# A change to a kernel

A Trainium2 kernel in raw Bass. Each change is traced through the code before it is run; then its result is given, and at the end why.

## The inputs

From the reference program:

~~~python
D_MODEL = 2048
BATCH = 1
SEQ = 256
DEPTH = 2
SB_HEADS = 8
SB_HEAD_DIM = 128
SB_WIDTH = SB_HEADS * SB_HEAD_DIM
QUERY_BLOCK = 128
SSM_WIDTH = D_MODEL // 4
SSM_GROUP = 16
SSM_GROUPS = SSM_WIDTH // SSM_GROUP
SSM_STATE = 64
SCAN_CHUNK = 128
DT_MIN = 1e-3
DT_MAX = 1e-1
MEM_TOKENS = 256
MEM_HEADS = 4
MEM_HEAD_DIM = 128
MEM_WIDTH = MEM_HEADS * MEM_HEAD_DIM
N_BRANCHES = 3
IN_WIDTH = 3 * SB_WIDTH + SSM_WIDTH + MEM_WIDTH + N_BRANCHES * D_MODEL
D_FF = ((8 * D_MODEL + 3 * 256 - 1) // (3 * 256)) * 256
DN_ALPHA = (2 * DEPTH) ** 0.25
DN_BETA = (8 * DEPTH) ** -0.25
LN_EPS = 1e-5
kernel_name = "hybrid_sb_s5_mem_deepnorm"
~~~

The reference program's inputs, by name, type and shape:

~~~text
x: float32 [1, 256, 2048]
mem: float32 [1, 256, 2048]
w_in: float32 [2, 2048, 10240]
b_in: float32 [2, 10240]
sb_w_out: float32 [2, 1024, 2048]
ssm_lambda_re: float32 [2, 32, 64]
ssm_lambda_im: float32 [2, 32, 64]
ssm_log_dt: float32 [2, 32]
ssm_b_re: float32 [2, 32, 64, 16]
ssm_b_im: float32 [2, 32, 64, 16]
ssm_c_re: float32 [2, 32, 16, 64]
ssm_c_im: float32 [2, 32, 16, 64]
ssm_d: float32 [2, 512]
ssm_w_glu: float32 [2, 512, 1024]
ssm_w_out: float32 [2, 512, 2048]
mem_w_kv: float32 [2, 2048, 1024]
mem_w_out: float32 [2, 512, 2048]
w_o: float32 [2, 2048, 2048]
ln1_g: float32 [2, 2048]
ln1_b: float32 [2, 2048]
ffn_w_gate_up: float32 [2, 2048, 11264]
ffn_w_down: float32 [2, 5632, 2048]
ln2_g: float32 [2, 2048]
ln2_b: float32 [2, 2048]
~~~

## The kernel

This version passes the check below. Parts that the changes do not touch are left out, as marked.

~~~python
from contextlib import ExitStack
import numpy as np
import concourse.bass as bass
from concourse import mybir
F32 = mybir.dt.float32
F32R = mybir.dt.float32r
BF16 = mybir.dt.bfloat16
I32 = mybir.dt.int32
ACT = mybir.ActivationFunctionType
ALU = mybir.AluOpType
AX_X = mybir.AxisListType.X
P = 128
# ... lines 13 to 15 left out
KD = D // P
DEPTH = 2
HEADS = 8
SBW = HEADS * P
SSMW = 512
GROUPS = 32
STATE = 64
GC = 16
# ... lines 24 to 27 left out
ALPHA = float((2 * DEPTH) ** 0.25)
# ... lines 29 to 54 left out
CH_ALL = DEPTH * CH_LAYER
# ... lines 56 to 71 left out
    before = PHASES[ORDER[ORDER.index(ph) - 1]][1]
# ... lines 73 to 87 left out
def trunk(nc, x, mem, w_in, b_in, sb_w_out, lam_re_d, lam_im_d, log_dt_d, b_re_d, b_im_d, c_re_d,
# ... lines 89 to 91 left out
    with ctx:
        def sb(name, shape, dt=F32, stack=ctx):
            return stack.enter_context(nc.sbuf_tensor(name, shape, dt))
        def sem(name):
            return ctx.enter_context(nc.semaphore(name))
        memT_save = nc.dram_tensor("memT_save", (P, KD * 2 * T), F32, kind="Internal").ap()
        tab_save = nc.dram_tensor("tab_save", (DEPTH * 4, P, 4 * P), F32, kind="Internal").ap()
# ... lines 99 to 101 left out
        xs = sb("xs", [P, KD, 2 * T], F32R)
# ... lines 103 to 114 left out
        b_nat = sb("b_nat", [P, 2, 32, GC], stack=region)
        b_bar = sb("b_bar", [P, 4, 32, GC], stack=region)
        c_nat = sb("c_nat", [P, 2, 8, STATE], stack=region)
# ... lines 118 to 121 left out
        stage = sb("stage", [P, 5, 4 * P], stack=region)
# ... lines 123 to 157 left out
        sc = sb("sc", [P, 24, 32], stack=region)
# ... lines 159 to 188 left out
        qb_s = sb("qb_s", [P, DEPTH, HEADS])
# ... lines 190 to 204 left out
        bank = [banks[:, b, :] for b in range(8)]
        BU, Z, S, VO, Y = (bank[2], bank[3], bank[4], bank[6]), bank[4], bank[5], bank[6], bank[7]
        U_BANK = ((6, 7, 4, 5), (4, 5, 6, 7))
        raw_full = [sem(f"raw_full{s}") for s in range(RAWS)]
        hi_ready, lo_ready, half_done = sem("hi_ready"), sem("lo_ready"), sem("half_done")
        first_out, tile_out, rows_out = sem("first_out"), sem("tile_out"), sem("rows_out")
        odd_step, dt_step, c_out = sem("odd_step"), sem("dt_step"), sem("c_out")
        ssm_T, ssm_out = sem("ssm_T"), sem("ssm_out")
        x_in, mem_in = [sem(f"x_in{q}") for q in range(4)], [sem(f"mem_in{q}") for q in range(2)]
        par_in, ssm_in = sem("par_in"), sem("ssm_in")
        masks, consts = sem("masks"), sem("consts")
        par_T, par_out = sem("par_T"), sem("par_out")
        init_T, init_hi, init_lo = sem("init_T"), sem("init_hi"), sem("init_lo")
        setup = sem("setup")
        tab_T, tab_out = sem("tab_T"), sem("tab_out")
        tab_saved = [sem(f"tab_saved{q}") for q in range(5)]
# ... lines 221 to 228 stand in the diff
                                                        sem("tri_done"), sem("w_ready"))
        vt_done, v_copied, attn_done = sem("vt_done"), sem("v_copied"), sem("attn_done")
        s_done, sm_step, p_exp = sem("s_done"), sem("sm_step"), sem("p_exp")
        pt_done, pt_copied, o_hi, o_lo = sem("pt_done"), sem("pt_copied"), sem("o_hi"), sem("o_lo")
        glu_th, glu_m, glu_hi, glu_lo = sem("glu_th"), sem("glu_m"), sem("glu_hi"), sem("glu_lo")
        gate_th, merge_step, merge_hi, merge_lo = (sem("gate_th"), sem("merge_step"), sem("merge_hi"),
                                                   sem("merge_lo"))
        stats_done, ln_step, norm_done, ln_T = sem("stats_done"), sem("ln_step"), sem("norm_done"), sem("ln_T")
        ln_T_first = sem("ln_T_first")
        aff_dve, aff_act, xs_hi, xs_lo = sem("aff_dve"), sem("aff_act"), sem("xs_hi"), sem("xs_lo")
        norm_act, sum_tail = sem("norm_act"), sem("sum_tail")
        gbh_in, resid_step, resid_done = sem("gbh_in"), sem("resid_step"), sem("resid_done")
        ffn_th, ffn_step, ffn_hi, ffn_lo = sem("ffn_th"), sem("ffn_step"), sem("ffn_hi"), sem("ffn_lo")
        gb_in, stored = sem("gb_in"), sem("stored")
        dve_affine, diag_ready = sem("dve_affine"), sem("diag_ready")
        pe_affine, act_affine = sem("pe_affine"), sem("act_affine")
# ... lines 245 to 261 left out
        def V(k):
            return sc[:, k, :]
# ... lines 264 to 298 left out
        def _(sp):
            for j, d in enumerate((lam_re_d, lam_im_d)):
                sp.dma_start(ssm_nat[0:GROUPS, j, :], d.rearrange("l (j g) p -> (l j) (g p)", g=2)
                              ).then_inc(ssm_in, 16)
            sp.dma_start(dt_nat[0:GROUPS, :], log_dt_d.rearrange("l (j g) -> (l j) g", g=2)).then_inc(ssm_in, 16)
            def load_x(q):
                sp.dma_start(rows[:, :, 512 * q:512 * q + 512],
                             x.rearrange("b (m p) d -> p (b m) d", p=P)[:, :, 512 * q:512 * q + 512]).then_inc(x_in[q], 16)
            def load_mem(q):
                sp.dma_start(mem_rows[:, :, 1024 * q:1024 * q + 1024],
                             mem.rearrange("b (m p) d -> p (b m) d", p=P)[:, :, 1024 * q:1024 * q + 1024]
                             ).then_inc(mem_in[q], 16)
            def load(ph, l, i, c, pieces):
                g = chunk_no(ph, l, i, c)
                if ph != "U" or l:
                    sp.wait_ge(lo_ready, g * 2 + (HALF_CREDIT + 2 - 2 * reuse_distance(ph, c)))
                slot = PHASES[ph][1][c]
                for dst, src in pieces(raw[:, slot, :]):
                    sp.dma_start(dst, src).then_inc(raw_full[slot], 16)
            def columns(w, col):
                return lambda r: [(r.rearrange("p (k n) -> p k n", n=P),
                                   w.rearrange("(k p) n -> p k n", p=P)[:, :, bass.ds(col, P)])]
            def two_columns(a, b, k0, ks=8):
                def pieces(r):
                    rr = r.rearrange("p (k n) -> p k n", n=256)
                    return [(rr[:, :, j * P:(j + 1) * P],
                             w.rearrange("(k p) n -> p k n", p=P)[:, k0:k0 + ks, col:col + P])
                            for j, (w, col) in enumerate((a, b))]
                return pieces
            def b_columns(d, l, j0, j1):
                return d[l].rearrange("(j g) p c -> (g p) j c", g=2)[:, j0:j1]
            def c_columns(d, l, q0, q1):
                return d[l].rearrange("(q g) c p -> (g c) q p", g=8)[:, q0:q1]
            def load_ssm_first():
                for j, d in enumerate((b_re_d, b_im_d)):
# ... lines 334 to 346 stand in the diff
                of_x = (w, 3 * SBW), (w, 3 * SBW + SSMW)
                if l == 0:
                    load_x(0)
                    for h in range(2):
                        for dst, src in two_columns(*of_x, 4 * h, 4)(raw[:, 0, h * HALF:(h + 1) * HALF]):
                            sp.dma_start(dst, src).then_inc((u_first, raw_full[0])[h], 16)
                    for q in range(1, 4):
                        load_x(q)
                    load("U", 0, 0, 1, two_columns(*of_x, 8))
                    for h in range(2):
                        load_mem(h)
                        load("U", 0, 0, 2 + h, two_columns(*of_mem, 8 * h))
                    load_ssm_first()
                else:
                    for c in range(4):
                        load("U", l, 0, c, two_columns(*(of_x if c > 1 else of_mem), 8 * (c % 2)))
                def branch_turn(ph, i, t, first=False):
                    cols = [(w, t * 256), (w, t * 256 + SBW), (w, t * 256 + 2 * SBW),
                            (w, t * 256 + P), (w, t * 256 + SBW + P), (w, t * 256 + 2 * SBW + P)]
                    if ph == "BR":
                        cols += [(w_mem, (t + 1) * P), (w_mem, (t + (MEMW // P + 1)) * P),
# ... lines 368 to 375 stand in the diff
                    branch_turn("BR", i, i)
                branch_turn("BL", 0, 3)
                def load_gate(ph, i, col, b, c):
                    load(ph, l, i, c, columns(w_in[l], (col + (3 * SBW + SSMW + MEMW + b * D) // P) * P))
                def load_glu(c, two):
                    gv = w_glu[l].rearrange("(k p) (ab t n) -> t p k ab n", p=P, ab=2, n=P)
                    def pieces(r):
                        rr = r.rearrange("p (t k ab n) -> p t k ab n", t=2, k=4, ab=2)
                        return [(rr[:, t, :, ab], gv[2 * two + t][:, :, ab]) for t in range(2) for ab in range(2)]
                    load("GLU", l, 0, c, pieces)
                def load_branches(ph, i, col, c):
                    def pieces(r):
                        rr = r.rearrange("p (k n) -> p k n", n=P)
                        at, got = 0, []
                        for w in (sb_w_out[l], ssm_w_out[l], mem_w_out[l]):
                            v = w.rearrange("(k p) n -> p k n", p=P)
# ... lines 392 to 401 left out
                with sp.Fori(0, 15) as i:
# ... lines 403 to 412 left out
                def load_norm(v, part):
                    sp.wait_ge(resid_done, 4 * v + 2 * part)
                    for j, gb in enumerate(((ln1_g, ln1_b), (ln2_g, ln2_b))[v % 2]):
                        sp.dma_start(gbh[:, j, :], bass.AP(tensor=gb[v // 2].tensor,
                                                           offset=gb[v // 2].offset + 1024 * part,
                                                           ap=[[0, P], [1, 1024]])).then_inc(gbh_in, 16)
                if l:
                    sp.wait_ge(glu_lo, 4 * l + 4)
                    load_norm(2 * l - 1, 0)
                for i in range(2):
                    for c in range(8):
# ... lines 424 to 427 left out
                        load("WO", l, i, c, block_rows(w_o[l], slice(2 * c, 2 * c + 2), 1024 * i))
                def ffn_loads(i, first=False):
# ... lines 430 to 432 left out
                    if first:
# ... lines 434 to 438 left out
                with sp.Fori(1, 10) as i:
                    ffn_loads(i)
                ffn_loads(10)
            sp.wait_ge(lo_ready, 2 * CH_ALL + HALF_CREDIT)
            for j, v in enumerate((ln2_g[DEPTH - 1], ln2_b[DEPTH - 1])):
                sp.dma_start(raw[:, j, :], bass.AP(tensor=v.tensor, offset=v.offset, ap=[[0, P], [1, D]])
                             ).then_inc(gb_in, 16)
            def store_copied(j):
                m, c, _ = PE_PIECES[j]
                sp.wait_ge(act_affine, j + 1)
                sp.dma_start(out[0, m * P:(m + 1) * P, 512 * c:512 * c + 512], piece(rows, m, c)).then_inc(stored, 16)
            def store_formed(j):
                m, c = DVE_PIECES[j]
                sp.wait_ge(dve_affine, len(PE_PIECES) + 2 * j + 2)
                sp.dma_start(out[0, m * P:(m + 1) * P, 512 * c:512 * c + 512], piece(rows, m, c)).then_inc(stored, 16)
# ... lines 454 to 458 left out
            sp.wait_ge(stored, 16 * TT * 4)
        @block.gpsimd
        def _(pool):
# ... lines 462 to 473 left out
            link, ts, tt, stt, exp, count = chain(pool, setup, 0)
            pool.wait_ge(ssm_in, 48)
            link(pool.tensor_copy(ssm_nat[0:GROUPS, 2, :].rearrange("p (g s) -> p g s", g=2),
                                  dt_nat[0:GROUPS, :].rearrange("p (g s) -> p g s", s=1)
                                  .broadcast_to([GROUPS, 2, STATE])))
            link(pool.memset(b_blk[:].rearrange("p a q c -> p (a q c)"), 0.0))
            pool.wait_ge(dt_step, ANGLE_STEPS)
            def early(ins):
                count[0] += 1
                ins.then_inc(setup, 1)
                pool.wait_ge(setup, count[0] - 1)
# ... lines 485 to 517 left out
            ett(V(14), V(12), V(13), ALU.subtract)
# ... lines 519 to 536 left out
            ett(V(12), V(16), V(0), ALU.mult)
            ett(V(9), V(9), V(20), ALU.mult)
            tt(V(10), V(12), V(11), ALU.subtract)
            tt(V(10), V(10), V(20), ALU.mult)
            assert count[0] == F_STEPS, count
            pool.wait_ge(par_out, 2)
            for l in range(DEPTH):
                ts(qb_s[:, l, :], par[:, l, 0:HEADS], SCALE)
            for k in range(8):
                re, im = powers[:, k, :], powers[:, 8 + k, :]
                if k == 7:
                    ts(powers[:, 16 + k, :], im, -1.0)
                    break
                ets(V(21), re, 2.0, ALU.mult)
                ett(V(4), re, re, ALU.mult)
                ett(powers[:, 9 + k, :], V(21), im, ALU.mult)
                ett(V(5), im, im, ALU.mult)
# ... lines 554 to 570 stand in the diff
                    pool.wait_ge(memT_saved, 16)
                with pool.Fori(0, 16) as i:
                    n = i + 16 * l
                    pool.wait_ge(merge_step, n * 5 + 10)
                    pool.tensor_copy(mT[:, bass.ds(i, 1), 0:T], acc[:]).then_inc(merge_hi, 1)
                    pool.wait_ge(merge_hi, n + 1)
                    pool.tensor_tensor(mT[:, bass.ds(i, 1), T:2 * T], acc[:], mT[:, bass.ds(i, 1), 0:T].bitcast(F32),
                                       ALU.subtract).then_inc(merge_lo, 1)
                gh = chunk_no("FF", l, 0, 0) * 2 + 1
                ff_first = hl_slot("FF", 0, 1)
                pool.wait_ge(hi_ready, gh + 1)
                pool.wait_ge(lo_ready, gh + HALF_CREDIT)
                pool.tensor_tensor(lo[:, ff_first, :], raw[:, PHASES["FF"][1][0], HALF:2 * HALF],
                                   hi[:, ff_first, :].bitcast(F32), ALU.subtract).then_inc(lo_ready, 1)
        @block.scalar
        def _(act):
            def hi_half(ph, l, i, c, h, whole=True):
# ... lines 588 to 621 left out
            for l in range(DEPTH):
# ... lines 623 to 628 left out
            def early_half(j):
                if j < 8:
                    if j == 0:
                        act.wait_ge(u_first, 32)
# ... lines 633 to 641 left out
                act.wait_ge(half_done, chunk_no("BR", l, 0, 0) * 2 + (h + 1))
                act.activation(hi[:, hl_slot("BR", 0, h), :], raw[:, slot, h * HALF:(h + 1) * HALF], ACT.Copy
                               ).then_inc(hi_ready, 1)
            for k in range(2 * KD):
                dst = xs if k < KD else mT
                act.wait_ge(init_T, k + 1)
                act.activation(dst[:, k % KD, 0:T], bank[k % 4][:, 0:T], ACT.Copy).then_inc(init_hi, 1)
                for j in INIT_SPLITS.get(k, ()):
                    early_half(j)
                if k == 13:
                    act.wait_ge(par_T, 1)
                    act.activation(par[:, 0:2, 0:116],
                                   bank[7][:, 0:2 * P].rearrange("p (a c) -> p a c", a=2)[:, :, 0:116], ACT.Copy
                                   ).then_inc(par_out, 1)
                    act.activation(par[:, 2, 0:64], bank[7][:, 2 * P:2 * P + 64], ACT.Copy).then_inc(par_out, 1)
            def c_blocks(q0, q1):
                act.wait_ge(odd_step, 4)
# ... lines 659 to 665 stand in the diff
                        act.activation(c_blk[:, r, q0:q1, 64 * g2:64 * g2 + 64], c_nat[:, r, q0:q1], ACT.Identity,
                                       bias=0.0, scale=odd[:, which:which + 1]).then_inc(c_out, 1)
            def b_blocks(j0, j1):
                act.wait_ge(setup, 2)
# ... lines 670 to 676 stand in the diff
                        act.activation(v[:, j0:j1, GC * g2:GC * g2 + GC], b_bar[64 * g2:64 * g2 + 64, 2 * r, j0:j1],
                                       ACT.Copy).then_inc(blk_out, 1)
            c_blocks(0, 1)
            act.wait_ge(init_lo, 2 * KD)
            act.dma_start(memT_save, mT[:].rearrange("p k t -> p (k t)").bitcast(F32)).then_inc(memT_saved, 16)
            def load_tables(n, a, full):
                act.dma_start(tab[:, 2 * a:2 * a + 2].rearrange("p a c -> p (a c)"),
                              tab_save.rearrange("q p c -> p q c")[:, bass.ds(n, 1), 2 * a * P:(2 * a + 2) * P]
                              ).then_inc(full, 16)
            def norm(l, which):
                v = 2 * l + which
                ph, i, c = ("U", 0, 0) if which else ("FF", 0, 0)
                def centre(q):
                    y = rows[:, 1, CENTRES[q]:CENTRES[q + 1]]
                    if q == 0:
                        act.wait_ge(ln_step, LN_STEPS * (v + 1))
# ... lines 693 to 700 left out
                def hi_first():
                    g, b = norm_cols(l, which, 0)
                    act.wait_ge(ln_T_first, l + 1)
                    act.activation(xs[:, 0, 0:T], bank[6][:, 0:T], ACT.Identity, bias=b, scale=g).then_inc(xs_hi, 1)
                def hi_part(k):
# ... lines 706 to 709 left out
                    act.activation(xs[:, k, 0:T], xf[:, k % 4, :], ACT.Copy).then_inc(xs_hi, 1)
# ... lines 711 to 727 left out
                        centre(2 + k // 2)
                    if k in (10, 14) and not which:
                        hi_half("FF", l, 0, 2, (k - 10) // 4)
                    if which:
                        for j in NORM_SPLITS.get(k, ()):
                            if j < 8:
                                hi_half("U", l + 1, 0, j // 2, j % 2)
                            else:
                                branch_half(l + 1, j % 2)
            for l in range(DEPTH):
                for k, col in enumerate((None, None, bias_col(l, 24), bias_col(l, 28))):
                    first_half("U", l, 0, k, bank[U_BANK[l][k]], done("U", l, 0, 1 if l and k < 2 else 3), col)
                    if l == 0 and k == 1:
                        b_blocks(0, 4)
                def table(q):
                    act.wait_ge(tab_T, q + 1)
# ... lines 744 to 750 stand in the diff
                    act.wait_ge(tab_out, q + 1)
                    act.dma_start(tab_save[q], stage[:, s, :]).then_inc(tab_saved[s], 16)
                def branch_turn(ph, i, turn, first=False):
                    n = turn + 4 * l
                    last = ph == "BL"
                    def split(c):
                        split_next(ph, l, i, c)
                    def tile(c, bias_tile=None, scale=1.0, bias=None):
                        if bias is None and bias_tile is not None:
                            bias = bias_col(l, bias_tile)
                        first_half(ph, l, i, c, bank[c % 2], done(ph, l, i, c), bias, scale)
                    def copy_bu(j):
                        act.wait_ge(bu_done, n * 4 + (j + 1))
                        act.wait_ge(y_done, n * 4 + (j + 1))
                        act.activation(scan[:, j],
                                       BU[j][:, :].rearrange("p (r t) -> p r t", r=2), ACT.Copy
# ... lines 767 to 786 left out
                        act.activation(dst, src[:, T:2 * T], ACT.Copy).then_inc(o_hi, 1)
                    split(0)
                    if first:
                        table(0)
                    else:
                        act.wait_ge(y_done, n * 4 + 4)
                        load_tables(n, 1, tab_c_full)
                    copy_bu(0)
                    copy_bu(1)
                    if first:
                        act.wait_ge(setup, F_STEPS + DEPTH)
                    tile(0, scale=SCALE, bias=qb_s[:, l, bass.ds(turn * 2, 1)])
                    split(1)
                    copy_bu(2)
                    copy_bu(3)
                    act.wait_ge(gelu_step, n * 5 + 4)
# ... lines 803 to 809 stand in the diff
                    for t in range(TT):
                        act.wait_ge(sm_step, n * 5 + 7)
                        act.wait_ge(pt_done, n + 1)
                        act.activation(prob[:, t, :], S[:, t * T:(t + 1) * T], ACT.Exp, bias=sm[:, 2 + t:3 + t],
                                       scale=SCALE, accum_out=sm[:, 4 + t:5 + t]).then_inc(p_exp, 1)
# ... lines 815 to 846 stand in the diff
                    if first:
                        for q in range(5):
                            act.wait_ge(tab_saved[q], 32 if q < 2 else 16)
                        act.wait_ge(bu_done, n * 4 + 4)
                        load_tables(n + 1, 0, tab_b_full)
                    out_hi(0, VO, sbT[:, bass.ds(turn * 2, 1), 0:T])
                    copy_v(1, S, vm_s, 2)
                    tile(5, turn * 2 + 17)
                    softplus(1)
                    if last:
                        split_next("GLU", l, 0, 0)
                        out_hi(1, S, mmT[:, bass.ds(turn, 1), 0:T])
                        first_half("GLU", l, 0, 0, bank[0], done("GLU", l, 0, 0), bias_col(l, 32))
                        split_next("GLU", l, 0, 1)
                        weights(1)
                        copy_v(2, VO, v_s, 4)
                        first_half("GLU", l, 0, 1, bank[1], done("GLU", l, 0, 1), bias_col(l, 48))
# ... lines 864 to 934 left out
                last_l = l == DEPTH - 1
# ... lines 936 to 939 left out
                def ffn_turn(i, first, last):
                    n = i + 11 * l
                    for c in range(12):
# ... lines 943 to 948 left out
                        elif not (first and c < 2):
# ... lines 950 to 969 left out
            act.wait_ge(ln_step, LN_STEPS * 2 * DEPTH - 1)
            for m in range(TT):
                act.activation(diag[:, m, :], ident[:], ACT.Copy, scale=rv[:, 1, m:m + 1]).then_inc(diag_ready, 1)
            for j, (m, c, b) in enumerate(PE_PIECES):
# ... lines 974 to 979 left out
        def _(dve):
# ... lines 981 to 996 left out
            def lo_half(slot, s, h, gh):
                dve.wait_ge(hi_ready, gh + 1)
                dve.tensor_tensor(lo[:, s, :], raw[:, slot, h * HALF:(h + 1) * HALF], hi[:, s, :].bitcast(F32),
                                  ALU.subtract).then_inc(lo_ready, 1)
# ... lines 1001 to 1010 left out
            link, ts, tt, stt, exp, count = chain(dve, dt_step, 1)
            dve.wait_ge(ssm_T, 1)
            dve.tensor_copy(sc[:, 0:3, :], bank[7][:, 0:96].rearrange("p (a c) -> p a c", a=3)).then_inc(ssm_out, 1)
# ... lines 1014 to 1020 left out
            def angle():
# ... lines 1022 to 1027 left out
                assert count[0] == ANGLE_STEPS, count
# ... lines 1029 to 1035 left out
            f_re = sc[:, 9:10, 0:4].rearrange("p a j -> p j a").broadcast_to([P, 4, GC])
            f_im = sc[:, 10:11, 0:4].rearrange("p a j -> p j a").broadcast_to([P, 4, GC])
            def bar(dst, a, b, op):
                dve.tensor_tensor(b_bar[:, dst, 0:4], a, b, op).then_inc(bar_first, 1)
            for k in range(2 * KD):
                dst = xs if k < KD else mT
                dve.wait_ge(init_hi, k + 1)
                dve.tensor_tensor(dst[:, k % KD, T:2 * T], bank[k % 4][:, 0:T],
                                  dst[:, k % KD, 0:T].bitcast(F32), ALU.subtract).then_inc(init_lo, 1)
# ... lines 1045 to 1048 left out
                if k == 7:
                    exp(8, 6, 22, 23)
                    assert count[0] == DT_STEPS, count
            dve.wait_ge(setup, F_STEPS)
            dve.wait_ge(bc_first, 16 * 4)
            bar(0, b_nat[:, 0, 0:4], f_re, ALU.mult)
            bar(1, b_nat[:, 1, 0:4], f_im, ALU.mult)
            bar(2, b_nat[:, 1, 0:4], f_re, ALU.mult)
            bar(3, b_nat[:, 0, 0:4], f_im, ALU.mult)
            dve.wait_ge(bar_first, 4)
            bar(0, b_bar[:, 0, 0:4], b_bar[:, 1, 0:4], ALU.subtract)
            bar(2, b_bar[:, 2, 0:4], b_bar[:, 3, 0:4], ALU.add)
            def weight_half(l, j):
                lo_half(PHASES["U"][1][j // 2], j % HLS, j % 2, chunk_no("U", l, 0, 0) * 2 + j)
            def norm(l, which):
# ... lines 1064 to 1070 left out
                if which and l < DEPTH - 1:
# ... lines 1072 to 1087 left out
                if v == 2 * DEPTH - 1:
                    def scaled(m, c):
                        y = piece(rows, m, c)
                        dve.scalar_tensor_tensor(out=y, in0=y, scalar=mv[:, m, 0:1], in1=piece(raw, 0, c),
                                                 op0=ALU.subtract, op1=ALU.mult).then_inc(dve_affine, 1)
                    dve.wait_ge(gb_in, 32)
                    for j, (m, c, _) in enumerate(PE_PIECES):
                        scaled(m, c)
                    for j, (m, c) in enumerate(DVE_PIECES):
# ... lines 1097 to 1107 left out
                def centre(q):
                    y = rows[:, 0, CENTRES[q]:CENTRES[q + 1]]
                    dve.tensor_scalar(y, y, mv[:, 0, 0:1], rv[:, 1, 0:1], ALU.subtract, ALU.mult).then_inc(norm_done, 1)
# ... lines 1111 to 1117 left out
                def lo_part(k):
# ... lines 1119 to 1121 left out
                    dve.tensor_tensor(xs[:, k, T:2 * T], xf[:, k % 4, :], xs[:, k, 0:T].bitcast(F32), ALU.subtract
# ... lines 1123 to 1160 left out
            def residual(v, q):
# ... lines 1162 to 1165 left out
                dve.scalar_tensor_tensor(out=y, in0=y, scalar=ALPHA,
                                         in1=gbh[:, 0:1, c:c + 512].broadcast_to([P, TT, 512]), op0=ALU.mult,
                                         op1=ALU.mult).then_inc(resid_step, 1)
                dve.wait_ge(resid_step, 4 * v + q + 1)
                dve.scalar_tensor_tensor(out=y, in0=gbh[:, 1:2, c:c + 512].broadcast_to([P, TT, 512]), scalar=ALPHA,
# ... lines 1171 to 1182 left out
            def row_stats(m, n, count, before):
                dve.wait_ge(rows_out, before + 1)
                for j in range(count):
# ... lines 1186 to 1195 left out
            for l in range(DEPTH):
# ... lines 1197 to 1201 left out
                for k, dst in enumerate((vm_f, km_f, u_f, qm_f)):
# ... lines 1203 to 1205 left out
                def branch_turn(ph, i, turn, first=False):
# ... lines 1207 to 1212 left out
                    def scan_states(pair, first, last_):
                        def steps(e):
                            X = scan[:, 2 * pair + e]
                            def at_times(start, stride, count):
                                return X[:, :, start:start + stride * (count - 1) + 1:stride]
# ... lines 1218 to 1228 left out
                        if first == 0:
                            dve.wait_ge(bu_copied, n * 4 + (2 * pair + 4))
                        for q in range(first, last_):
# ... lines 1232 to 1251 left out
                    def out_lo(k, src, dst, hi_part):
                        dve.wait_ge(o_hi, n * 3 + (k + 1))
                        dve.tensor_tensor(dst, src[:, T:2 * T], hi_part.bitcast(F32), ALU.subtract).then_inc(o_lo, 1)
                    def part_of(t, k, lo_side):
                        return t[:, bass.ds(k, 1), T:2 * T] if lo_side else t[:, bass.ds(k, 1), 0:T]
                    def gelu():
# ... lines 1258 to 1271 left out
                        dve.scalar_tensor_tensor(out=part_of(gT, turn, 1), in0=gel_t[:], scalar=0.5,
                                                 in1=part_of(gT, turn, 0).bitcast(F32), op0=ALU.mult,
                                                 op1=ALU.subtract).then_inc(gelu_step, 1)
                    split(0)
                    if first:
# ... lines 1277 to 1375 left out
                def glu_low(t):
                    dve.wait_ge(glu_hi, 4 * l + t + 1)
                    dve.scalar_tensor_tensor(out=ssmT[:, t, T:2 * T], in0=glu_pair(t)[0], scalar=0.5,
                                             in1=ssmT[:, t, 0:T].bitcast(F32), op0=ALU.mult,
                                             op1=ALU.subtract).then_inc(glu_lo, 1)
# ... lines 1381 to 1430 left out
                last_l = l == DEPTH - 1
                def ffn_turn(i, first, last):
# ... lines 1433 to 1435 left out
                    for c in range(12):
# ... lines 1437 to 1442 left out
                        elif not (first and c < 2) and not (last and c == 10):
# ... lines 1444 to 1453 left out
                        if first and c in (2, 4, 6, 8):
                            residual(2 * l, c // 2 - 1)
                        if c < 8 and c % 2:
# ... lines 1457 to 1462 left out
                            if q % 2:
# ... lines 1464 to 1472 left out
                                dve.tensor_tensor(hT[:, 2 * a:2 * a + 2, T:2 * T], hh[:],
                                                  hT[:, 2 * a:2 * a + 2, 0:T].bitcast(F32),
                                                  ALU.subtract).then_inc(ffn_lo, 1)
                        elif c in (9, 11):
                            nn = (c - 9) // 2
                            if first and nn == 0:
# ... lines 1479 to 1492 left out
        def _(pe):
            def product(ph, l, i, c, h, dst, x_t, k0, first, last):
# ... lines 1495 to 1497 left out
                for k2 in range(0, 8, 2):
                    for k in (k2, k2 + 1):
                        pe.matmul(dst[:, :], hi[:, s, k * P:(k + 1) * P], x_t[:, k0 + k, :],
                                  start=first and k == 0, stop=False)
# ... lines 1502 to 1505 left out
            def pair_k(ph, l, i, c, k, base, last, x_t):
# ... lines 1507 to 1510 left out
                at = (slice(kk * 256, kk * 256 + P), slice(kk * 256 + P, kk * 256 + 2 * P))
# ... lines 1512 to 1517 left out
            def block_terms(src, k, m, s, j, dst, first, last):
                w = slice(512 * j, 512 * j + 512)
                xh, xl = src[:, k, m * P:(m + 1) * P], src[:, k, T + m * P:T + (m + 1) * P]
                pe.matmul(dst, xh, hi[:, s, w], start=first, stop=False)
                pe.matmul(dst, xh, lo[:, s, w], start=False, stop=False)
                return pe.matmul(dst, xl, hi[:, s, w], start=False, stop=last)
            def block_half(ph, l, i, c, h, src, k, base, first, last):
                s = hl_slot(ph, c, h)
                pe.wait_ge(lo_ready, chunk_no(ph, l, i, c) * 2 + (h + 1 + HALF_CREDIT))
                for m in range(TT):
                    for j in range(2):
                        ins = block_terms(src, k, m, s, j, bank[base + 2 * m + j], first, last)
                ins.then_inc(half_done, 1)
            def block_tail(ph, l, i, c, src, k, base, first):
                pe.wait_ge(lo_ready, chunk_no(ph, l, i, c) * 2 + (2 + HALF_CREDIT))
                for m in range(TT):
                    for j in range(2):
                        for h in range(2):
                            ins = block_terms(src, k + h, m, hl_slot(ph, c, h), j, bank[base + 2 * m + j],
                                              first and h == 0, h == 1)
# ... lines 1538 to 1561 left out
            def keep_awake(count):
                for _ in range(count):
# ... lines 1564 to 1568 left out
            for k in range(2 * KD):
# ... lines 1570 to 1575 left out
                pair_k("U", 0, 0, k // 8, kk, 4 if k < KD else 6, kk == KD - 1, xs if k < KD else mT)
# ... lines 1577 to 1613 left out
                        turn(k)
                for k in range(KD):
                    if k + 4 < KD and (k or which):
                        turn(k + 4)
                    pe.wait_ge(xs_lo, 16 * v + k + 1)
                    step(k)
                    if k == 0 and not which:
                        turn(4)
            for l in range(DEPTH):
                if l:
                    def first_state(k):
                        pair_k("U", l, 0, 2 + k // 8, k, 6, k == KD - 1, xs)
                    pe.wait_ge(memT_full, 16 * l)
                    norm(l - 1, 1, first_state)
                def table(q):
                    if q == 0:
                        pe.wait_ge(blk_out, 4)
# ... lines 1631 to 1638 stand in the diff
                    ins.then_inc(tab_T, 1)
                def branch_turn(ph, i, turn, first=False):
                    n = turn + 4 * l
                    last = ph == "BL"
                    def half(c, x_t, h):
                        if h == 0 and (turn or c):
                            pe.wait_ge(tile_out, tile_no(ph, l, i, c) + 1)
                        product(ph, l, i, c, h, bank[c % 2], x_t, 8 * h, h == 0, h == 1)
                    def gemm(c, x_t):
                        half(c, x_t, 0)
                        half(c, x_t, 1)
                    def got(c):
                        pe.wait_ge(tile_out, tile_no(ph, l, i, c) + (1 + TILE_CREDIT))
                    def state_inputs():
                        pe.wait_ge(bu_copied, n * 4 + 2)
                        pe.wait_ge(w_ready, n * 2 + 1)
                        pe.wait_ge(pt_copied, n + 1)
                        pe.wait_ge(o_lo, n * 3 + 1)
                        for a in range(2):
                            for j in range(4):
                                r = slice(32 * j, 32 * j + 32)
# ... lines 1660 to 1663 left out
                    def state_outputs():
                        pe.wait_ge(ks_step, n * (12 * SCAN_STEPS) + (12 * SCAN_STEPS + 1))
                        pe.wait_ge(gelu_step, n * 5 + 1)
                        for a in range(2):
                            for j in range(4):
                                r = slice(32 * j, 32 * j + 32)
# ... lines 1670 to 1700 left out
                    def first_table(q):
                        if first:
                            if q == 1:
                                pe.wait_ge(bu_copied, n * 4 + 4)
                            table(q)
                    half(0, xs, 0)
                    first_table(0)
                    if first:
                        half(0, xs, 1)
# ... lines 1710 to 1714 left out
                    if not first:
                        half(0, xs, 1)
                    got(-1)
                    for t in range(TT):
                        ins = pe.matmul(S[:, t * T:(t + 1) * T], qm_f[:, t * P:(t + 1) * P], km_f[:], start=True,
                                        stop=True)
                    ins.then_inc(s_done, 1)
                    gemm(1, xs)
                    gemm(2, xs)
                    got(1)
                    pe.wait_ge(bu_copied, n * 4 + 6)
                    z(0)
                    first_table(1)
                    first_table(2)
                    pe.wait_ge(sm_step, n * 5 + 10)
                    for mt in range(2):
                        for t in range(TT):
                            ins = pe.transpose(S[:, mt * T + t * P:mt * T + (t + 1) * P],
                                               prob[:, t, mt * P:(mt + 1) * P], ident[:])
# ... lines 1734 to 1749 stand in the diff
                    gemm(5, xs)
                    pe.wait_ge(v_copied, n * 3 + 3)
                    for mt in range(2):
                        ins = pe.matmul(S[:, T:2 * T], vm_s[:, mt, :], probT[:, mt, :], start=mt == 0, stop=mt == 1)
                    ins.then_inc(attn_done, 1)
                    got(4)
                    z(1)
                    if last:
                        pe.wait_ge(tile_out, tile_no("GLU", l, 0, 0) + 1)
                        for h in range(2):
                            product("GLU", l, 0, 0, h, bank[0], xs, 8 * h, h == 0, h == 1)
                    else:
                        gemm(6, mT)
                    got(5)
                    pe.wait_ge(o_lo, n * 3 + 2)
                    v_turn(2, v_f, VO)
                    tri(1)
                    if last:
                        pe.wait_ge(tile_out, tile_no("GLU", l, 0, 1) + 1)
                        for h in range(2):
                            product("GLU", l, 0, 1, h, bank[1], xs, 8 * h, h == 0, h == 1)
# ... lines 1771 to 1773 left out
                    if last:
                        pe.wait_ge(tile_out, tile_no("GLU", l, 0, 0) + 1 + TILE_CREDIT)
                        product("GLU", l, 0, 2, 0, bank[0], xs, 0, True, False)
                    else:
                        gemm(8, xs)
                        half(9, xs, 0)
                    if last:
                        product("GLU", l, 0, 2, 1, bank[0], xs, 8, False, True)
                    if not first:
                        pe.wait_ge(tab_c_full, n * 16)
                    state_outputs()
                    if not last:
                        half(9, xs, 1)
# ... lines 1787 to 1791 left out
                def branch_products(ph, i, c, k0, order=((1, ssmT), (2, mmT)), ready=None):
# ... lines 1793 to 1796 left out
                    for b, src in order:
# ... lines 1798 to 1800 left out
                        at = [slice((4 * (b - 1) + k) * P, (4 * (b - 1) + k + 1) * P) for k in range(4)]
# ... lines 1802 to 1808 left out
                def glu_blocks(t, ks):
# ... lines 1810 to 1812 left out
                    for ab in range(2):
# ... lines 1814 to 1819 left out
                        for k in ks:
                            w = slice(k * 256 + ab * P, k * 256 + (ab + 1) * P)
# ... lines 1822 to 1838 left out
                with pe.Fori(0, 15) as i:
                    def gate_product(c, k):
                        pe.wait_ge(tile_out, tile_no("G", l, i, k) - 1)
                        for h in range(2):
                            product("G", l, i, c, h, bank[k], xs, 8 * h, h == 0, h == 1)
# ... lines 1844 to 1858 left out
                def ffn_pair(i, q):
                    for k in range(KD):
                        pair_k("FF", l, i, 2 * q + k // 8, k, PAIR_BANK[q], k == KD - 1, xs)
# ... lines 1862 to 1873 left out
                def first_pair(k):
                    if k == 0:
                        pe.wait_ge(rows_out, sums_no("FF", l, 0, 0))
                    pair_k("FF", l, 0, k // 8, k, PAIR_BANK[0], k == KD - 1, xs)
                pe.wait_ge(rows_out, sums_no("WO", l, 1, 0))
                for k in range(20):
                    pe.matmul(bank[0], ident_r[:], xs[:, k % KD, :], start=True, stop=True)
# ... lines 1881 to 1893 left out
            at = sums_no("FF", DEPTH - 1, 10, 0)
            for j, (m, c, b) in enumerate(PE_PIECES):
                pe.wait_ge(rows_out, at + (2 if b >= 4 else 3 + b))
                pe.matmul(bank[b], ident[:], piece(raw, 1, c), start=True, stop=False)
            for j, (m, c, b) in enumerate(PE_PIECES):
# ... lines 1899 to 1923 left out
~~~

## The check

Each version is built for the chip and then run in the instruction-level simulator with its race detector on. The run must end, and the outputs must be finite and agree with the reference within bounds. A version can fail by a data race, a semaphore race, a deadlock, NaN or inf, wrong values, a read of memory that it has not written, or a refusal by the build. The simulator fills memory that was never written with NaN and refuses most reads of bytes that still belong to an earlier tile. The race detector takes semaphore waits and drains, with what follows from them, as order. Queue order serves between TensorE's matmuls and transposes, except in the row-tile case below; on another engine it does not order a compute instruction's write after an earlier compute instruction's read, whatever the distance. It also counts as data races, when nothing orders them, two engines on one PSUM bank and 32-partition quadrant, reads included; two matmuls from different row tiles of one tiling mode into one bank and quadrant; and two Pool instructions in which different Q7 cores both read or both write the same 16 partitions, the cores being counted from each operand's start partition. A wait on an engine's compute instruction covers its earlier compute instructions. Most reads of SBUF or PSUM bytes last written under another tensor's name are refused, padding included.

## Change 1, to the kernel above

~~~diff
--- before.py
+++ after.py
@@ -221,8 +221,10 @@
         memT_saved, memT_full = sem("memT_saved"), sem("memT_full")
         tab_b_full, tab_c_full, du_done = sem("tab_b_full"), sem("tab_c_full"), sem("du_done")
         pw_ready, pads = sem("pw_ready"), sem("pads")
-        bar_first, bar_rest, blk_out = sem("bar_first"), sem("bar_rest"), sem("blk_out")
-        bc_first, b_rest, c_rest, u_first = sem("bc_first"), sem("b_rest"), sem("c_rest"), sem("u_first")
+        bar_first, blk_out = sem("bar_first"), sem("blk_out")
+        bar_rest = [sem(f"bar_rest{l}") for l in range(DEPTH)]
+        bc_first, u_first = sem("bc_first"), sem("u_first")
+        b_rest, c_rest = [sem(f"b_rest{l}") for l in range(DEPTH)], [sem(f"c_rest{l}") for l in range(DEPTH)]
         bu_done, bu_copied, ks_step, y_done = sem("bu_done"), sem("bu_copied"), sem("ks_step"), sem("y_done")
         gelu_step, gelu_act = sem("gelu_step"), sem("gelu_act")
         z_done, soft_act, sp_step, tri_done, w_ready = (sem("z_done"), sem("soft_act"), sem("sp_step"),
@@ -334,13 +336,12 @@
                     sp.dma_start(b_nat[:, j, 0:4, :], b_columns(d, 0, 0, 4)).then_inc(bc_first, 16)
                 for j, d in enumerate((c_re_d, c_im_d)):
                     sp.dma_start(c_nat[:, j, 0:1, :], c_columns(d, 0, 0, 1)).then_inc(bc_first, 16)
-            def load_ssm_rest():
+            def load_ssm_rest(l):
+                j0, q0 = (4, 1) if l == 0 else (0, 0)
                 for j, d in enumerate((b_re_d, b_im_d)):
-                    sp.dma_start(b_nat[:, j, 4:16, :], b_columns(d, 0, 4, 16)).then_inc(b_rest, 16)
-                    sp.dma_start(b_nat[:, j, 16:32, :], b_columns(d, 1, 0, 16)).then_inc(b_rest, 16)
+                    sp.dma_start(b_nat[:, j, 16 * l + j0:16 * l + 16, :], b_columns(d, l, j0, 16)).then_inc(b_rest[l], 16)
                 for j, d in enumerate((c_re_d, c_im_d)):
-                    sp.dma_start(c_nat[:, j, 1:4, :], c_columns(d, 0, 1, 4)).then_inc(c_rest, 16)
-                    sp.dma_start(c_nat[:, j, 4:8, :], c_columns(d, 1, 0, 4)).then_inc(c_rest, 16)
+                    sp.dma_start(c_nat[:, j, 4 * l + q0:4 * l + 4, :], c_columns(d, l, q0, 4)).then_inc(c_rest[l], 16)
             for l in range(DEPTH):
                 w, w_mem = w_in[l], w_kv[l]
                 of_mem = (w_mem, MEMW), (w_mem, 0)
@@ -368,8 +369,8 @@
                                  (w, (t + (3 * SBW // P + 1)) * P), (w, (t + ((3 * SBW + SSMW) // P + 1)) * P)]
                     for c, (src, col) in enumerate(cols):
                         load(ph, l, i, c, columns(src, col))
-                        if first and c == 1:
-                            load_ssm_rest()
+                        if first and c in (1, 2):
+                            load_ssm_rest(c - 1)
                 if l == 0:
                     branch_turn("BR", 0, 0, True)
                 for i in range(1 - l, 3):
@@ -554,17 +555,19 @@
                 ets(powers[:, 16 + k, :], im, -1.0, ALU.mult)
                 tt(powers[:, k + 1, :], V(4), V(5), ALU.subtract)
             assert count[0] == SETUP_STEPS, count
-            rest = slice(4, 32)
-            f_re = sc[:, 9:10, rest].rearrange("p a j -> p j a").broadcast_to([P, 28, GC])
-            f_im = sc[:, 10:11, rest].rearrange("p a j -> p j a").broadcast_to([P, 28, GC])
-            pool.wait_ge(b_rest, 16 * 4)
-            for dst, (src, f) in enumerate(((0, f_re), (1, f_im), (1, f_re), (0, f_im))):
-                pool.tensor_tensor(b_bar[:, dst, rest], b_nat[:, src, rest], f, ALU.mult).then_inc(bar_rest, 1)
-            pool.wait_ge(bar_rest, 4)
-            pool.tensor_tensor(b_bar[:, 0, rest], b_bar[:, 0, rest], b_bar[:, 1, rest], ALU.subtract
-                               ).then_inc(bar_rest, 1)
-            pool.tensor_tensor(b_bar[:, 2, rest], b_bar[:, 2, rest], b_bar[:, 3, rest], ALU.add
-                               ).then_inc(bar_rest, 1)
+            for l in range(DEPTH):
+                cols = slice(16 * l + (0 if l else 4), 16 * l + 16)
+                count = cols.stop - cols.start
+                f_re = sc[:, 9:10, cols].rearrange("p a j -> p j a").broadcast_to([P, count, GC])
+                f_im = sc[:, 10:11, cols].rearrange("p a j -> p j a").broadcast_to([P, count, GC])
+                pool.wait_ge(b_rest[l], 16 * 2)
+                for dst, (src, f) in enumerate(((0, f_re), (1, f_im), (1, f_re), (0, f_im))):
+                    pool.tensor_tensor(b_bar[:, dst, cols], b_nat[:, src, cols], f, ALU.mult).then_inc(bar_rest[l], 1)
+                pool.wait_ge(bar_rest[l], 4)
+                pool.tensor_tensor(b_bar[:, 0, cols], b_bar[:, 0, cols], b_bar[:, 1, cols], ALU.subtract
+                                   ).then_inc(bar_rest[l], 1)
+                pool.tensor_tensor(b_bar[:, 2, cols], b_bar[:, 2, cols], b_bar[:, 3, cols], ALU.add
+                                   ).then_inc(bar_rest[l], 1)
             pool.wait_ge(init_T, KD)
             for l in range(DEPTH):
                 if l == 0:
@@ -659,7 +662,7 @@
                 if q0 == 0:
                     act.wait_ge(bc_first, 16 * 4)
                 else:
-                    act.wait_ge(c_rest, 16 * 4)
+                    act.wait_ge(c_rest[q0 // 4], 16 * 2)
                 for r in range(2):
                     for g2 in range(2):
                         which = 2 * r + (1 - g2)
@@ -670,7 +673,7 @@
                 if j0 == 0:
                     act.wait_ge(bar_first, 6)
                 else:
-                    act.wait_ge(bar_rest, 6)
+                    act.wait_ge(bar_rest[j0 // 16], 6)
                 for r in range(2):
                     for g2 in range(2):
                         v = b_blk[64 * g2:64 * g2 + 64, r].rearrange("p q (j c) -> p (q j) c", c=32)
@@ -744,7 +747,7 @@
                     if q == 0:
                         act.activation(tab[:].rearrange("p a c -> p (a c)"), bank[2][:, :], ACT.Copy).then_inc(tab_out, 1)
                         return
-                    s = (q - 1) % 5
+                    s = (0, 1, 3, 2, 4, 0, 1)[q - 1]
                     if q > 5:
                         act.wait_ge(tab_saved[s], 16)
                     act.activation(stage[:, s, :], bank[2 + q % 2][:, :], ACT.Copy).then_inc(tab_out, 1)
@@ -803,7 +806,7 @@
                     act.activation(gel_y[:], u_f[:], ACT.Identity, bias=0.0, scale=bias_col(l, turn + 112)
                                    ).then_inc(du_done, 1)
                     if first:
-                        c_blocks(1, 8)
+                        c_blocks(1, 4)
                     elif not (last and l == DEPTH - 1):
                         act.wait_ge(bu_done, n * 4 + 4)
                         load_tables(n + 1, 0, tab_b_full)
@@ -815,32 +818,35 @@
                     tile(1, turn * 2 + 8)
                     split(2)
                     if first:
-                        b_blocks(4, 32)
+                        b_blocks(4, 16)
                     act.wait_ge(sm_step, n * 5 + 8)
                     for t in range(TT):
                         act.activation(prob[:, t, :], prob[:, t, :], ACT.Copy, scale=sm[:, 6 + t:7 + t]
                                        ).then_inc(sm_step, 1)
                     tile(2, turn * 2 + 16)
                     if first:
+                        act.wait_ge(bar_rest[1], 6)
                         table(1)
                         table(2)
                     softplus(0)
                     split(3)
                     if first:
+                        c_blocks(4, 8)
                         table(3)
-                        table(4)
                         act.wait_ge(setup, SETUP_STEPS)
                     act.wait_ge(pt_done, n + 2)
                     act.wait_ge(attn_done, n * 3 + 2)
                     act.activation(probT[:].rearrange("p a c -> p (a c)"), S[:, :], ACT.Copy).then_inc(pt_copied, 1)
                     tile(3, scale=SCALE, bias=qb_s[:, l, bass.ds(turn * 2 + 1, 1)])
                     if first:
+                        b_blocks(16, 32)
+                        table(4)
                         table(5)
-                        table(6)
                     split(4)
                     weights(0)
                     copy_v(0, VO, v_s, 3)
                     if first:
+                        table(6)
                         table(7)
                     tile(4, turn * 2 + 9)
                     split(5)
@@ -1631,8 +1637,8 @@
                         pe.wait_ge(c_out, 4)
                     else:
                         pe.wait_ge(tab_out, q - 1)
-                        pe.wait_ge(blk_out, 8)
-                        pe.wait_ge(c_out, 8)
+                        pe.wait_ge(blk_out, 8 if q < 4 else 12)
+                        pe.wait_ge(c_out, 8 if q < 4 else 12)
                     for r in range(4):
                         src = (b_blk, c_blk)[r // 2][:, r % 2, q, :]
                         ins = pe.transpose(bank[2 + q % 2][:, r * P:(r + 1) * P], src, ident[:])
@@ -1734,16 +1740,16 @@
                     ins.then_inc(pt_done, 1)
                     half(3, xs, 0)
                     first_table(3)
-                    first_table(4)
                     half(3, xs, 1)
-                    first_table(5)
-                    first_table(6)
                     got(2)
                     v_turn(0, v_f, VO)
                     tri(0)
                     half(4, xs, 0)
+                    first_table(4)
+                    first_table(5)
+                    half(4, xs, 1)
+                    first_table(6)
                     first_table(7)
-                    half(4, xs, 1)
                     attend(0)
                     pe.wait_ge(pt_copied, n + 2)
                     v_turn(1, vm_f, S)
~~~

### Trace

**Step 1. The hunks.**
- Semaphores: `bar_rest`, `b_rest`, `c_rest` become lists, one per layer.
- SP: `load_ssm_rest(l)` loads one layer's part of `b_nat`/`c_nat`, called after chunks 1 and 2 of the first BR turn.
- Pool: the `b_bar` products run once per layer and rebind `count`.
- ACT waits in `c_blocks`/`b_blocks` index the lists.
- ACT `table`: stage slots become (0,1,3,2,4,0,1).
- ACT turn: block builds are split into (1,4)/(4,8) and (4,16)/(16,32); a wait on `bar_rest[1]` is added; tables 4 to 7 move later.
- PE `table`: `blk_out`/`c_out` thresholds are 8 for q<4, else 12.
- PE turn: tables 4, 5 follow `half(4, xs, 0)`, and 6, 7 follow `half(4, xs, 1)`.

**Step 2. Are the loads complete and counted right?** For l=0, j0=4 and q0=1: `b_nat[:, j, 4:16]` takes `b_columns(d,0,4,16)`, 12 columns; `c_nat[:, j, 1:4]` takes 3. For l=1, `b_nat[:, j, 16:32]` takes 16 and `c_nat[:, j, 4:8]` takes 4. Shapes match, and the union with `load_ssm_first` is everything. Each semaphore gets two DMAs, 32, and the waiters ask `16 * 2`. The full total is required, so no partial increments can satisfy it.

**Step 3. Pool.** For l=0 `cols`=4:16, `count`=12; for l=1, 16:32 and 16. The broadcasts are [P,12,GC] and [P,16,GC], equal to the `b_bar` and `b_nat` slices. Does `count = cols.stop - cols.start` break `early`, whose closure does `count[0] += 1`? Its last printed use is in the powers loop before `assert count[0] == SETUP_STEPS`; everything after calls `pool` methods directly. That closes it. Four products raise `bar_rest[l]` to 4, the wait at 4 precedes the combining pair, and the end value is 6. All operands start at partition 0 in SBUF, so each Q7 core keeps its own partitions, and the waited 4 covers the read after write.

**Step 4. Indices on ACT.** `c_blocks(1,4)`: 1//4=0. `c_blocks(4,8)`: 4//4=1. `b_blocks(4,16)`: 4//16=0. `b_blocks(16,32)`: 16//16=1. Each call makes four increments, so `c_out` and `blk_out` go 4, 8, 12. A PE table q reads `b_blk[:, r, q]`, columns 4q to 4q+3, and `c_blk` q. For q=3 that is columns 12 to 15, covered by 8. For q=4 it is 16 to 19, needing 12. The ternary agrees. Later writes touch other q slices than the ones PE is reading.

**Step 5. Why do the stage slots change?** `stage` is 5 slots of 2048 B per partition. `b_nat` is 2·32·16·4 = 4096 B, and `b_bar` is 4·2048 B. Both are on `region`, as is `stage`, and the lines between are left out. If stage reuses their bytes from the start of `b_nat`, slots 0 and 1 are `b_nat`, and slots 2, 3, 4 are `b_bar` parts 0, 1, 2. This layout is only a hypothesis, but it should be tested.

Tables 1 and 2 write slots 0 and 1 while layer 1's `b_nat` might still be needed by Pool. The added `act.wait_ge(bar_rest[1], 6)` stands before `table(1)`; value 6 means all Pool reads of `b_nat` and of `b_bar` part 1 are finished. Table 3 writes slot 3, part 1. `b_blocks` reads `b_bar[..., 2 * r, ...]`, parts 0 and 2 only, so part 1 is dead. Table 4 writes slot 2 and table 5 writes slot 4, both after `b_blocks(16, 32)`.

ACT queue order does not order those writes after the ACT reads. However, `table(4)` waits `tab_T` 5, and PE's table 4 waits `blk_out` 12, which the ACT reads have to finish to reach. That loop supplies the order. `c_nat` would begin at byte 12288, past stage's 10240. Under this layout the order is sound; with separate bytes there is nothing to order.

**Step 6. Slot reuse and saves.** q=1→0, 2→1, 3→3, 4→2, 5→4, 6→0, 7→1. For q=6 the wait is `tab_saved[0]` 16; for q=7, `tab_saved[1]` 16. The final waits of 32 for slots 0, 1 and 16 for 2, 3, 4 match these counts. Each destination is still `tab_save[q]`, so contents stay in place.

**Step 7. PSUM banks.** Table q uses `bank[2 + q % 2]`. PE waits `tab_out` ≥ q-1, i.e. table q-2 copied: q=4 asks 3 (tables 0 to 2 out), q=7 asks 6 (through table 5). Table 1 still waits `bu_copied` for banks 2 and 3. The named banks of the interposed work are S=5, VO=6, Z=4, Y=7 and 0/1 for tiles. The body of `tri` is left out, and its destination is not guessed at.

**Step 8. Deadlock through the new SP and Pool order?** ACT waits `bar_rest[1]` after `tile(2)`. That needs `b_rest[1]`, issued right after the load of chunk 2, a load which `tile(2)` already requires. Pool's path before it waits on setup items, `par_out` and `b_rest[0]`, none raised after this ACT point. No cycle.

**Step 9. Deadlock between ACT and PE at tables 3 to 7?** ACT: table 3, probT copy, tile 3, `b_blocks(16,32)`, tables 4 and 5, `split(4)`, `weights(0)`, `copy_v(0)`, tables 6 and 7, tile 4. PE: half(3,0), table 3, half(3,1), `got(2)`, `v_turn(0)`, `tri(0)`, half(4,0), tables 4 and 5, half(4,1), tables 6 and 7, `attend(0)`.

ACT at table 4 needs PE through half(4,0). `got(2)` needs tile 2, already issued. `tri(0)` comes after `softplus(0)`, also issued. Does half(4,0) need `split(4)`? Chunk 0 of BR is split beforehand at init, and `split(0)` precedes `tile(0)` under the name `split_next`, so chunk 4 comes from `split(3)`, ahead of table 3. Its DVE half is in left-out lines that the diff leaves alone.

ACT at `split(4)` may need a freed hi slot from chunk 3 or 4. PE reaches half(4,1) right after table 5, with no further ACT work between. `weights(0)` and `copy_v(0)` consume `tri(0)` and `v_turn(0)`, both earlier on PE. Tables 6 and 7 then meet on both sides before `attend(0)`, which consumes the weights. Table 3 on ACT has `c_blocks(4,8)` before it, whose `c_rest[1]` DMA is issued next to `b_rest[1]`. The sequence advances.

**Step 10. Later uses.** `load_tables(n + 1, 0, tab_b_full)` follows the five `tab_saved` waits. `tab_c_full` loads come a turn later. Banks 2 and 3 are next written by `state_inputs` in turn 1, which waits `o_lo` 4, beyond turn 0's outputs that ACT issues after table 7.

**Step 11. Weighing.** No fault is found in printed lines. The riskiest access is the write of stage slots 2 and 4 against `b_bar` reads; `pe.wait_ge(blk_out, 8 if q < 4 else 12)` together with `act.wait_ge(tab_T, q + 1)` closes it, and the new `bar_rest[1]` wait closes slots 0, 1 and 3. The remaining doubt is the left-out allocation, `tri` and DVE lines, which could hide an overlap with `c_nat` or a cycle. The forecast is a pass.

Verdict before the run: it passes the check (chance of passing: 80 in 100).

### Result

The version passed the check.

## Why change 1 passed

A near version failed with a data race:

~~~text
RaceCondition: Single-core race (core 0)
WRITE(stage) without proper synchronization with prior op READ(b_nat) which is Pool instruction #120, but this WRITE is only synchronized with Pool instructions through #116.
Prior Instruction I-1165 :  PL TensorTensor out=[dt.float32@b_bar_set+1792:[[2048, 128], [1, 256]]] in=[dt.float32@b_nat_set+256:[[1024, 128], [1, 256]], dt.float32@sc_set+336:[[768, 128], [1, 16], [0, 16]]] op=AluOpType.mult  update:S[bar_rest1]++1
Current Instruction I-1436 : ACT Activation wait:S[tab_T]>=2 out=[dt.float32@stage_set:[[2560, 128], [1, 512]]] in=[dt.float32@banks_set+1536:[[4096, 128], [1, 512]], 0, 1, 0] func=ActivationFunctionType.Copy  update:S[tab_out]++1
~~~

From that version to this one:

~~~diff
--- before.py
+++ after.py
@@ -748,5 +748,5 @@
                         act.activation(tab[:].rearrange("p a c -> p (a c)"), bank[2][:, :], ACT.Copy).then_inc(tab_out, 1)
                         return
-                    s = (q - 1) % 5
+                    s = (0, 1, 3, 2, 4, 0, 1)[q - 1]
                     if q > 5:
                         act.wait_ge(tab_saved[s], 16)
@@ -826,4 +826,5 @@
                     tile(2, turn * 2 + 16)
                     if first:
+                        act.wait_ge(bar_rest[1], 6)
                         table(1)
                         table(2)
@@ -831,4 +832,5 @@
                     split(3)
                     if first:
+                        c_blocks(4, 8)
                         table(3)
                         act.wait_ge(setup, SETUP_STEPS)
@@ -838,5 +840,4 @@
                     tile(3, scale=SCALE, bias=qb_s[:, l, bass.ds(turn * 2 + 1, 1)])
                     if first:
-                        c_blocks(4, 8)
                         b_blocks(16, 32)
                         table(4)
~~~

The easiest break is the reuse of `region` bytes by `stage` while layer 1's `b_bar` products still run on Pool. The near version's message proves the overlap. Pool #120 reads `b_nat_set+256` and writes `b_bar_set+1792`. Since 1792 = 3·512 + 256, it is the fourth product of the l=1 pass. The ACT write to `stage_set` with `tab_T` >= 2 is `table(1)` into slot 0.

In that version ACT was ordered only through #116. By the count of six instructions per pass, #116 is likely the end of the l=0 pass, known through `bar_rest[0]`. PE's `blk_out` threshold of 8 for q=1 asks nothing of layer 1.

Here `act.wait_ge(bar_rest[1], 6)` stands before `table(1)`. The value 6 needs both combining instructions, which follow the wait at 4, so all four products have finished. The rule comes from the check: semaphore waits give order, and the two engines have no other order here.

The new slot tuple likely guards a second overlap. If `stage` starts where `b_nat` does, table 3 now takes slot 3, dead `b_bar` part 1. Slots 2 and 4, over parts 0 and 2, wait until `b_blocks(16, 32)` has read them, through `blk_out` 12 and `tab_T`. The old slot 2 for table 3 is not isolated by any run.

On a chip. No chip run of this version is shown, and a pass in the simulator leaves that open.

The trace in hindsight. The forecast was right. Step 5 decided it: it found the overlap and the `bar_rest[1]` wait that the near version lacks. Its layout was a guess; the message confirms that slot 0 meets layer 1's `b_nat` bytes, but not where slots 2 to 4 fall.

Step 1 is false in "tables 4 to 7 move later": on ACT, table 5 stays after `tile(3)` and table 7 after `copy_v(0, VO, v_s, 3)`; only tables 4 and 6 move to a later group.

Step 9 inferred the split chain from left-out code, and step 7 left the banks of `tri` open. The pass settles both for the simulator, showing no deadlock and no reported bank conflict.

To carry over. When a producer's work is split by layer and only part of it is awaited, check each staging write that reuses the inputs' bytes. The writer needs a wait covering the last reads of the other part too, and slot numbers must follow which bytes are already dead.
